# A change to a kernel

A Trainium2 kernel in Tile for eight cores. Each change is traced through the code before it is run; then its result is given, and at the end why.

## The inputs

From the reference program:

~~~python
D_MODEL = 1024
BATCH = 1
SEQ = 256
DEPTH = 1
HEAD_DIM = 64
NSA_HEADS = 8
NSA_KV_GROUPS = 2
NSA_REP = NSA_HEADS // NSA_KV_GROUPS
CMP_BLOCK = 32
CMP_STRIDE = 16
CMP_HIDDEN = 128
SLC_BLOCK = 64
SLC_TOP = 16
NSA_WINDOW = 512
NSA_QBLOCK = 64
FORCE_SCORE = 1.0e4
DIL_CONFIGS = ((128, 1), (512, 4), (2048, 16))
DIL_GROUPS = 3
DIL_HEADS_PER_GROUP = 4
DIL_HEADS = DIL_GROUPS * DIL_HEADS_PER_GROUP
DIL_QBLOCK = 128
D_FF = 2816
CONV_WIDTH = 3
RMS_EPS = 1e-6
NEG_INF = -1e30
D_IN = (NSA_HEADS * HEAD_DIM + 6 * NSA_KV_GROUPS * HEAD_DIM + 3 * NSA_HEADS
        + 3 * DIL_HEADS * HEAD_DIM + 2 * D_MODEL)
kernel_name = "hybrid_nsa_dilated_gated_merge"
_drawn_inputs = setup_float32
def setup_float32(seed: int = 0) -> dict:
    key = jax.random.key(0)
    ks = jax.random.split(key, 20)
    f = jnp.float32
    dh = HEAD_DIM
    def nrm(k, shape, scale):
        return jax.random.normal(k, shape, f) * scale
    return {
        "x": jax.random.normal(ks[0], (BATCH, SEQ, D_MODEL), f),
        "g_mix": 1.0 + nrm(ks[1], (DEPTH, D_MODEL), 0.01),
        "w_in": nrm(ks[2], (DEPTH, D_MODEL, D_IN), D_MODEL ** -0.5),
        "pe_cmp_k": nrm(ks[3], (DEPTH, CMP_BLOCK, dh), 0.1),
        "w_cmp_k1": nrm(ks[4], (DEPTH, CMP_BLOCK * dh, CMP_HIDDEN), (CMP_BLOCK * dh) ** -0.5),
        "w_cmp_k2": nrm(ks[5], (DEPTH, CMP_HIDDEN, dh), CMP_HIDDEN ** -0.5),
        "pe_cmp_v": nrm(ks[6], (DEPTH, CMP_BLOCK, dh), 0.1),
        "w_cmp_v1": nrm(ks[7], (DEPTH, CMP_BLOCK * dh, CMP_HIDDEN), (CMP_BLOCK * dh) ** -0.5),
        "w_cmp_v2": nrm(ks[8], (DEPTH, CMP_HIDDEN, dh), CMP_HIDDEN ** -0.5),
        "w_proj_nsa": nrm(ks[9], (DEPTH, NSA_HEADS * dh, D_MODEL), (NSA_HEADS * dh) ** -0.5),
        "w_proj_dil": nrm(ks[10], (DEPTH, DIL_HEADS_PER_GROUP * dh, D_MODEL), (DIL_HEADS_PER_GROUP * dh) ** -0.5),
        "w_out": nrm(ks[11], (DEPTH, D_MODEL, D_MODEL), D_MODEL ** -0.5),
        "g_ffn": 1.0 + nrm(ks[12], (DEPTH, D_MODEL), 0.01),
        "w_up": nrm(ks[13], (DEPTH, D_MODEL, 2 * D_FF), D_MODEL ** -0.5),
        "conv_w": nrm(ks[14], (DEPTH, CONV_WIDTH, D_FF), CONV_WIDTH ** -0.5),
        "conv_b": nrm(ks[15], (DEPTH, D_FF), 0.01),
        "w_down": nrm(ks[16], (DEPTH, D_FF, D_MODEL), D_FF ** -0.5),
        "g_final": 1.0 + nrm(ks[17], (D_MODEL,), 0.01),
    }
def setup_float32(seed=0):
    import zlib
    import numpy as np
    out = dict(_drawn_inputs(seed))
    spreads = {}
    factors = {'g_mix': 8.0,
     'pe_cmp_k': 8.0,
     'pe_cmp_v': 9.743,
     'g_ffn': 30.866,
     'conv_b': 41.613,
     'g_final': 33.064}
    for name, (base, spread) in spreads.items():
        noise = np.random.default_rng([zlib.crc32(name.encode()), seed]).standard_normal(out[name].shape)
        drawn = base * np.exp(spread * noise) if base else spread * noise
        out[name] = __import__('jax').numpy.asarray(drawn.astype(out[name].dtype))
    for name, factor in factors.items():
        out[name] = (out[name] * factor).astype(out[name].dtype)
    return out
def setup_inputs():
    return {k: jnp.asarray(v).astype(jnp.bfloat16) for k, v in setup_float32(0).items()}
~~~

## The kernel

This version passes the check below. Parts that the changes do not touch are left out, as marked.

~~~python
import ml_dtypes
import numpy as np
import concourse.bass as bass
from concourse import mybir
BF = mybir.dt.bfloat16
FH = mybir.dt.float16
F32 = mybir.dt.float32
ACTF = mybir.ActivationFunctionType
ALU = mybir.AluOpType
AX = mybir.AxisListType
GROUPS = [list(range(8))]
BIG = 1.0e30
EPS = 1e-6
DIL = ((128, 1), (512, 4), (2048, 16))
DBASE = 1304
def input_shard_spec():
    ax = ("core_a", "core_b", "hbm")
    return {
        "w_cmp_k1": (None, ax[1:], None),
        "w_cmp_v1": (None, ax[1:], None),
        "pe_cmp_k": (None, ax[1:], None),
        "pe_cmp_v": (None, ax[1:], None),
# ... lines 23 to 48 left out
    tab = np.zeros((8, 128, 20), np.float32)
# ... lines 50 to 62 left out
def kernel(tc, ins, outs):
    nc = tc.nc
    V, A, T, G, S = nc.vector, nc.scalar, nc.tensor, nc.gpsimd, nc.sync
# ... lines 66 to 72 left out
    pid = S.partition_id()
# ... lines 74 to 81 left out
    gg_v = pid_v // 4
    coff_v = (pid_v % 4) * 8
    with tc.sbuf_pool(name="sb", bufs=1) as sb, tc.psum_pool(name="ps", bufs=1) as psp:
        def st(name, shape, dt=BF):
            return sb.tile(shape, dt, name=name)
        def ps(shape, dt=F32, tag="ps", bufs=5):
            return psp.tile(shape, dt, name=tag, tag=tag, bufs=bufs)
        def ld(name, shape, src, dt=BF, eng=S):
            t = st(name, shape, dt)
            eng.dma_start(out=t[:], in_=src)
            return t
# ... lines 93 to 95 left out
        S.dma_start(out=x_sb[:, 0, :], in_=xin[:, 0, :])
        A.dma_start(out=x_sb[:, 1, :], in_=xin[:, 1, :])
# ... lines 98 to 101 left out
        idh = ld("idh", [128, 128], idh_d[:, :], FH, A)
        gmix_b = ld("gmix_b", [128, 8], ins["g_mix"][0].rearrange("(p k) -> p k", p=128), BF, A)
        wcb = st("wcb", [128, 8, 2, 64])
        S.dma_start(out=wcb[:, :, 0, :], in_=win[:, :, bass.ds(512 + gg * 64, 64)])
        S.dma_start(out=wcb[:, :, 1, :], in_=win[:, :, bass.ds(640 + gg * 64, 64)])
        tab = ld("tab", [128, 20], tab_d[bass.ds(pid, 1), :, :].rearrange("o p c -> (o p) c"), F32)
# ... lines 108 to 116 left out
        wk = ld("wk", [128, 8, 64], win[:, :, bass.ds(768 + ss * 256 + gg * 64, 64)])
# ... lines 118 to 122 left out
        S.dma_start(out=md[:], in_=md_d[bass.ds(ss, 1), :, :, :].rearrange("o p g k -> (o p) g k"))
        w2 = {n: ld("w2" + n, [128, 64], ins[f"w_cmp_{n}2"][0]) for n in "kv"}
        mcmp = ld("mcmp", [128, 2, 32], mcmp_d[:, :, :])
        def after(dma, what):
            tc.add_manual_dep(dma.ins, what.ins.name, mybir.DependencyInfo(mybir.DependencyClass.Sync, mybir.DependencyReason.DATA),
                              reason="late load")
        wvg = st("wvg", [128, 8, 134])
        wm = st("wm", [128, 8, 2, 128])
        cwr = st("cwr", [4, 352])
        wup = st("wup", [128, 8, 2, 352])
        wupi = ins["w_up"][0].rearrange("(k p) c -> p k c", p=128)
        def load_wup(h, j):
            return S.dma_start(out=wup[:, 2 * h:2 * h + 2, j, :], in_=wupi[:, 2 * h:2 * h + 2, bass.ds(2816 * j + pid * 352, 352)])
        wo = st("wo", [128, 8, 128])
        wo_src = ins["w_out"][0].rearrange("(p k) c -> p k c", p=128)
        def loads_mid(what):
            late = []
            def lda(t, src):
                late.append(S.dma_start(out=t, in_=src))
            lda(wvg[:, :, 128:134], win[:, :, bass.ds(1280 + pp * 6, 6)])
            lda(wvg[:, :, 0:64], win[:, :, bass.ds(896 + ss * 256 + gg * 64, 64)])
            lda(wvg[:, :, 64:128], win[:, :, bass.ds(DBASE + 2048 + pp * 64, 64)])
            for j in (1, 0):
                for h in range(2):
                    lda(wm[:, 4 * h:4 * h + 4, j, :], win[:, 4 * h:4 * h + 4, bass.ds(3608 + 1024 * j + pid * 128, 128)])
            wdl = st("wdl", [64, 4, 128])
            wna = st("wna", [128, 4, 128])
            gffn_b = st("gffn_b", [128, 1])
            lda(gffn_b[:], ins["g_ffn"][0].rearrange("(p o) -> p o", o=1))
            lda(cwr[0:3, :], ins["conv_w"][0])
            lda(cwr[3:4, :], ins["conv_b"][:, :])
            lda(wdl[:], ins["w_proj_dil"][0].rearrange("(k p) c -> p k c", p=64))
            lda(wna[:], ins["w_proj_nsa"][0].rearrange("(k p) c -> p k c", p=128))
            for h in range(2):
                lda(wo[:, 4 * h:4 * h + 4, :], wo_src[:, 4 * h:4 * h + 4, :])
            late.append(load_wup(0, 0))
            late.append(load_wup(1, 0))
            for d in late:
                after(d, what)
            return wdl, wna, gffn_b
        GC = st("GC", [128, 8, 30], F32)
        GD = st("GD", [64, 8, 256], FH)
# ... lines 165 to 168 left out
        GS = st("GS", [128, 8, 2], F32)
        G4 = [st(f"G4_{i}", [128, 8, 256]) for i in range(2)] + [st(f"G4_{2 + t}", [128, 6, 128]) for t in range(2)]
        GF = [st(f"GF_{t}", [128, 8, 1], F32) for t in range(2)]
        G5 = [st(f"G5_{t}", [128, 8, 128]) for t in range(2)]
        every = [GC, GD, G1b, *G1, *G2, *G3, GS, *G4, *GF, *G5]
        with tc.collective(replica_groups=GROUPS, shared_outs=[e[:] for e in every], sems=len(every)) as cc:
            sems = iter(cc.sems)
            def gather(dst, payload):
                sem = next(sems)
                cc.remote_dma_broadcast_einops(dst[:], payload, remote_sem=sem, repeat="R p f -> S p R f")
                cc.wait_inc(sem, 16, acquire=[dst[:]])
            def gather_rows(dst, payload, k):
                sem = next(sems)
                cc.remote_dma_broadcast_einops(dst[:], payload, remote_sem=sem, repeat="R (a k) f -> S (R a) k f", sizes={"k": k})
                cc.wait_inc(sem, 16, acquire=[dst[:]])
            def a2a(dst, payload):
                sem = next(sems)
                cc.remote_dma_broadcast_einops(dst[:], payload, remote_sem=sem, rearrange="R P S F -> S P R F")
                cc.wait_inc(sem, 16, acquire=[dst[:]])
            def warm(n, src, w=256, tag="ps"):
                j = ps([128, 256], tag=tag, bufs=5 if tag == "ps" else 1)
                for _ in range(n):
                    T.matmul(j[:, 0:w], src[:, 0:128], src[:, 0:w], start=True, stop=True)
            E = mybir.EngineType
# ... lines 193 to 206 left out
            gmix = st("gmix", [128, 8], F32)
            Vp = st("Vp", [128, 2, 4, 192], FH)
            hdk = st("hdk", [128, 32])
            hdv = st("hdv", [128, 4, 32])
            ones = st("ones", [128, 128])
            onesh = st("onesh", [128, 128], FH)
            dg = st("dg", [128, 5, 128], FH)
            usb = st("usb", [128, 3, 258])
            z8 = st("z8", [128, 8], F32)
# ... lines 216 to 236 left out
                    pt = [ps([128, 5, 128], tag="sd", bufs=1), ps([128, 3, 128])]
                    dv = [(0, 5, pt[0])]
                else:
                    pt = [ps([128, 4, 128]), ps([128, 3, 128]), ps([128, 1, 128], tag="acc", bufs=1)]
# ... lines 241 to 255 left out
            G.memset(usb[:, :, 0:2], 0.0)
            def proj(out_ap, w_of_k):
                for t in range(2):
                    for k in range(8):
                        T.matmul(out_ap[:, t * 128:(t + 1) * 128], w_of_k(k), hT[t][:, k, :], start=(t == 0 and k == 0),
                                 stop=(t == 1 and k == 7), skip_group_check=True)
            def projh(out_ap, w_of_k, t):
                for k in range(8):
                    T.matmul(out_ap, w_of_k(k), hT[t][:, k, :], start=(k == 0), stop=(k == 7))
            X = st("X", [128, 8, 15], FH)
# ... lines 266 to 269 left out
            def hidden():
                for kv in range(2):
                    r = slice(64 * kv, 64 * kv + 64)
                    ph = ps([128, 15])
                    for l in range(8):
                        T.matmul(ph[:], w1[r, l, :], X[r, l, :], start=(l == 0), stop=(l == 7))
                    A.activation(payc[:, 15 * kv:15 * kv + 15], ph[:], ACTF.Copy)
                gather(GC, payc[:])
            def blk_mm(j):
                pb = [ps([128, 128]) for t in range(2)]
                for t in range(2):
                    projh(pb[t][:], lambda k: wblk[:, k, j * 128:(j + 1) * 128], t)
                return pb
            def blk_out(j, pb):
                last = None
                for hh in range(2):
                    r = slice(64 * hh, 64 * hh + 64)
                    s0, s1 = (pb[t][r, :].rearrange("p (o f) -> p o f", o=1).to_broadcast([64, 2, 128]) for t in range(2))
                    A.activation(payd[:, j, hh, :, 0:128], s0, ACTF.Copy, scale=tab[r, 12:13])
                    last = V.tensor_scalar(payd[:, j, hh, :, 128:256], s1, tab[r, 12:13], None, ALU.mult)
                return last
# ... lines 291 to 302 left out
            wdl, wna, gffn_b = loads_mid(gate)
            G.memset(Vp[:], 0.0)
            G.memset(ones[:], 1.0 / 1024)
            G.memset(onesh[:], 1.0)
            sps = [ps([128, 2, 128 * (t + 1)]) for t in range(2)]
            def bias(t):
                n = 128 * (t + 1)
                for i in range(2):
                    T.matmul(sps[t][:, i, :], dg[:, i, :], mc[:, 256 - n:256], start=(i == 0), stop=False, skip_group_check=True)
            pk = ps([64, 256])
            proj(pk[:], lambda k: wk[:, k, :])
            kT = st("kT", [64, 256], FH)
            A.activation(kT[:], pk[:], ACTF.Copy)
            z = st("z", [128, 2, 15], F32)
            V.tensor_reduce(z[:], GC[:, bass.ds(gg_v * 4, 4), :].rearrange("p r (a b) -> p a b r", a=2), AX.X, ALU.add)
            z2 = st("z2", [128, 2, 15], F32)
            V.tensor_tensor(z2[:], z[:], z[:], ALU.mult)
            V.tensor_scalar(z2[:], z2[:], 0.044715, 1.0, ALU.mult, ALU.add)
            V.tensor_tensor(z2[:], z2[:], z[:], ALU.mult)
            Q = [st(f"Q{t}", [64, 2, 128], FH) for t in range(2)]
            nm = [st(f"nm{t}", [128, 2], F32) for t in range(2)]
            P = [st(f"P{t}", [128, 2, 128 * (t + 1)], FH) for t in range(2)]
            l = [st(f"l{t}", [128, 2], F32) for t in range(2)]
            for t in range(2):
                pq = ps([128, 128])
                projh(pq[:], lambda k: wq[:, k, :], t)
                bias(t)
                for i in range(2):
                    A.activation(Q[t][:, i, :], pq[64 * i:64 * i + 64, :], ACTF.Copy, scale=0.125)
            A.activation(z2[:], z2[:], ACTF.Tanh, scale=0.7978845608028654)
            for t in range(2):
                n = 128 * (t + 1)
                for i in range(2):
                    T.matmul(sps[t][:, i, :], Q[t][:, i, :], kT[:, :n], start=False, stop=True, skip_group_check=True)
                V.tensor_reduce(nm[t][:], sps[t][:], AX.X, ALU.max, negate=True)
                if t == 0:
                    V.scalar_tensor_tensor(hdk[:, 0:15], z2[:, 0, :], 1.0, z[:, 0, :], ALU.add, ALU.mult)
            sd = ps([128, 3, 256], tag="sd", bufs=1)
            def dbias(g):
                T.matmul(sd[:, g, :], dg[:, 2 + g, :], md[:, g, :], start=(g != 1), stop=False, skip_group_check=True)
            for g in range(3):
                dbias(g)
            for g in range(3):
                T.matmul(sd[:, g, :], GD[:, g, bass.ds(ss_pe * 128, 128)], GD[:, 3 + g, :], start=False, stop=True, skip_group_check=True)
            pkc = ps([64, 32])
            T.matmul(pkc[:], w2["k"][:], hdk[:], start=True, stop=True)
            kcT = st("kcT", [64, 32], FH)
            for t in range(2):
                for i in range(2):
                    A.activation(P[t][:, i, :], sps[t][:, i, :], ACTF.Exp, bias=nm[t][:, i:i + 1], accum_out=l[t][:, i:i + 1])
                if t == 0:
                    A.activation(kcT[:], pkc[:], ACTF.Copy, scale=0.5)
            pg = ps([128, 2, 6])
            for t in range(2):
                for k in range(8):
                    T.matmul(pg[:, t, :], hT[t][:, k, :], wvg[:, k, 128:134], start=(k == 0), stop=(k == 7), skip_group_check=True)
            tg = st("tg", [128, 2, 6], F32)
            A.activation(tg[:], pg[:], ACTF.Tanh, scale=0.5)
            sc = ps([128, 4, 32])
            for j in range(4):
                T.matmul(sc[:, j, :], dg[:, j // 2, :], mcmp[:, j % 2, :], start=(j == 0), stop=False, skip_group_check=True)
            for j in range(4):
                T.matmul(sc[:, j, :], Q[j % 2][:, j // 2, :], kcT[:], start=False, stop=True, skip_group_check=True)
            pvt = ps([128, 2, 2, 64], FH)
            for b in range(2):
                for g in range(2):
                    T.transpose(pvt[:, b, g, :], GD[:, 6 + g, b * 128:(b + 1) * 128], idh[0:64, 0:64])
            vc_s = st("vc_s", [128, 64])
            gw = st("gw", [128, 2, 2], F32)
            gcm = st("gcm", [128, 2, 2], F32)
            G.tensor_scalar(gw[:], tg[:, :, bass.ds(1 + ss_g, 4)][:, :, 0:4:3], 1.0, 0.5, ALU.add, ALU.mult)
            G.tensor_scalar(gcm[:].rearrange("p i t -> p t i"), tg[:, :, 0:6:3], 1.0, None, ALU.add)
            G.tensor_tensor(gcm[:].rearrange("p i t -> p (i t)"), gcm[:].rearrange("p i t -> p (i t)"), tab[:, 8:12], ALU.mult)
            pvs = []
            for t in range(2):
                pv = ps([128, 128])
                pvs.append(pv)
                for k in range(8):
                    T.matmul(pv[:], hT[t][:, k, :], wvg[:, k, 0:128], start=(k == 0), stop=(k == 7))
            nmd = st("nmd", [128, 1], F32)
            r = [st(f"r{t}", [128, 2], F32) for t in range(2)]
            mcx = st("mcx", [128, 4], F32)
            sc_s = st("sc_s", [128, 4, 32], F32)
            sc_e = st("sc_e", [128, 4, 32], F32)
            V.tensor_reduce(nmd[:], sd[:], AX.XY, ALU.max, negate=True)
            Pd = st("Pd", [128, 3, 256], FH)
            ld_ = st("ld_", [128, 1], F32)
            A.activation(Pd[:], sd[:], ACTF.Exp, bias=nmd[:], accum_out=ld_[:])
            for t in range(2):
                V.reciprocal(r[t][:], l[t][:])
            V.tensor_reduce(mcx[:], sc[:], AX.X, ALU.max)
            V.tensor_tensor(sc_s[:], sc[:], mcx[:].rearrange("p (a o) -> p a o", o=1).to_broadcast([128, 4, 32]), ALU.subtract)
            A.activation(sc_e[:], sc_s[:], ACTF.Exp)
            A.activation(Vp[:, :, 1:3, 64:128], pvt[:], ACTF.Copy)
            for t in range(2):
                A.activation(Vp[:, t, 0:4:3, 64:128], pvs[t][:].rearrange("p (a b) -> p a b", a=2), ACTF.Copy)
            D = [st(f"D{t}", [128, 2, 128], FH) for t in range(2)]
            PT = [st(f"PT{t}", [128, 2, 128 * (t + 1)], FH) for t in range(2)]
            def nsa_d(t, eng):
                for i in range(2):
                    eng.tensor_scalar(D[t][:, i, :], idh[:], r[t][:, i:i + 1], gw[:, t, i:i + 1], ALU.mult, ALU.mult)
            nsa_d(1, G)
            nsa_d(0, V)
            V.reciprocal(ld_[:], ld_[:])
            Dd = st("Dd", [128, 128], FH)
            V.tensor_scalar(Dd[:], idh[:], ld_[:], None, ALU.mult)
            lc = st("lc", [128, 4], F32)
            V.tensor_reduce(lc[:], sc_e[:], AX.X, ALU.add)
            V.scalar_tensor_tensor(hdv[:, :, 0:15], z2[:, 1:2, :].to_broadcast([128, 4, 15]), 1.0,
                                   z[:, 1:2, :].to_broadcast([128, 4, 15]), ALU.add, ALU.mult)
            V.reciprocal(lc[:], lc[:])
            Pc = st("Pc", [128, 4, 32], FH)
            sg = st("sg", [128, 2, 256], F32)
            pzs = {}
            def merge_mm(j, ts=(0, 1), ks=range(8)):
                if j not in pzs:
                    pzs[j] = ps([128, 256])
                for t in ts:
                    for k in ks:
                        T.matmul(pzs[j][:, t * 128:(t + 1) * 128], wm[:, k, j, :], hT[t][:, k, :], start=(t == 0 and k == 0),
                                 stop=(t == 1 and k == 7), skip_group_check=True)
                return pzs[j]
            def merge_act(j, pz):
                A.activation(sg[:, j, :], pz[:], ACTF.Tanh, scale=0.5)
                G.tensor_scalar(sg[:, j, :], sg[:, j, :], 1.0, 0.5, ALU.add, ALU.mult)
            pps = {}
            def nsa_p(t):
                pps[t] = ps([128, 2, 128]) if t == 0 else ps([128, 4, 128], tag="sd", bufs=1)
                for i in range(2):
                    for b in range(t + 1):
                        T.matmul(pps[t][:, i * (t + 1) + b, :], P[t][:, i, b * 128:(b + 1) * 128], D[t][:, i, :],
                                 start=True, stop=True, skip_group_check=True)
            def nsa_pv(t):
                for i in range(2):
                    for b in range(t + 1):
                        T.matmul(O_ps[t][:], Vp[:, b, 0, 64 - 64 * i:192 - 64 * i],
                                 PT[t][:, i, b * 128:(b + 1) * 128], start=(i == 0 and b == 0), stop=False, skip_group_check=True)
            O_ps = [ps([128, 128], tag="acc", bufs=1)]
            nsa_p(0)
            merge_mm(1, (0,), range(4))
            ppd = [ps([128, 2, 256]), ps([128, 1, 256])]
            for g in range(3):
                for b in range(2):
                    T.matmul(ppd[g // 2][:, g % 2, b * 128:(b + 1) * 128], Pd[:, g, b * 128:(b + 1) * 128], Dd[:], start=True, stop=True,
                             skip_group_check=True)
            nsa_p(1)
            pvc = ps([128, 64])
            T.matmul(pvc[:], hdv[:].rearrange("p a b -> p (a b)"), w2["v"][:], start=True, stop=True)
            merge_mm(1, (0,), range(4, 8))
            A.activation(PT[0][:], pps[0][:], ACTF.Copy)
            PTd = [st(f"PTd{g}", [128, 2, 128], FH) for g in range(3)]
            V.tensor_copy(PTd[0][:].rearrange("p a b -> p (a b)"), ppd[0][:, 0, :])
            V.tensor_tensor(lc[:], lc[:], gcm[:].rearrange("p a b -> p (a b)"), ALU.mult)
            V.tensor_tensor(Pc[:], sc_e[:], lc[:].rearrange("p (a o) -> p a o", o=1).to_broadcast([128, 4, 32]), ALU.mult)
            V.tensor_copy(PTd[1][:].rearrange("p a b -> p (a b)"), ppd[0][:, 1, :])
            A.activation(vc_s[:], pvc[:], ACTF.Copy)
            VC = st("VC", [128, 2, 2, 64])
            G.tensor_tensor(VC[:], vc_s[:].rearrange("p (a b c) -> p a b c", a=1, b=1).to_broadcast([128, 2, 2, 64]),
                            tab[:, 13:17].rearrange("p (a b c) -> p a b c", a=2, b=2).to_broadcast([128, 2, 2, 64]), ALU.mult)
            A.activation(PTd[2][:].rearrange("p a b -> p (a b)"), ppd[1][:, 0, :], ACTF.Copy)
            A.activation(PT[1][:].rearrange("p i (b q) -> p (i b) q", b=2), pps[1][:], ACTF.Copy)
            nsa_pv(0)
            ptc = ps([128, 128], FH)
            T.transpose(ptc[:], Pc[:].rearrange("p a b -> p (a b)"), idh[:])
            PTc = st("PTc", [128, 128], FH)
            V.tensor_copy(PTc[:], ptc[:])
            Od = ps([64, 128])
            for n, g in enumerate((0, 2, 1)):
                for b in range(2):
                    T.matmul(Od[:], Vp[:, b, 1 + g, 64:128], PTd[g][:, b, :], start=(n == 0 and b == 0), stop=(n == 2 and b == 1))
            pay1b = st("pay1b", [64, 128])
            A.activation(pay1b[:], Od[:], ACTF.Copy)
            gather(G1b, pay1b[:])
            O_ps.append(ps([128, 128]))
            T.matmul(O_ps[0][:], VC[:, 0, :, :], PTc[:], start=False, stop=True, skip_group_check=True)
            nsa_pv(1)
            T.matmul(O_ps[1][:], VC[:, 1, :, :], PTc[:], start=False, stop=True, skip_group_check=True)
            pay1 = [st(f"pay1_{t}", [128, 128]) for t in range(2)]
            V.tensor_copy(pay1[0][:], O_ps[0][:])
            gather(G1[0], pay1[0][:])
            gate = A.activation(pay1[1][:], O_ps[1][:], ACTF.Copy)
            gather(G1[1], pay1[1][:])
            pz1 = merge_mm(1, (1,))
            merge_act(1, pz1)
            pz0 = merge_mm(0)
            merge_act(0, pz0)
            A.activation(dmy[:, 2:3], sg[:, 0, 0:1], ACTF.Gelu_apprx_tanh)
            for h, j in ((2, 0), (3, 0), (0, 1), (1, 1)):
                after(load_wup(h, j), gate)
            gffn = st("gffn", [128, 1], F32)
            G.tensor_copy(gffn[:], gffn_b[:])
            mb = st("mb", [128, 256], F32)
            ma = st("ma", [128, 256], F32)
# ... lines 496 to 502 left out
            for t in range(2):
                h = slice(t * 128, t * 128 + 128)
                ya = ps([128, 128])
                for R in range(8):
                    T.matmul(ya[:], wna[:, R // 2, :], G1[t][:, R, :], start=(R == 0), stop=(R == 7))
                V.tensor_tensor(ma[:, h], ya[:], sg[:, 0, h], ALU.mult)
                gate2 = V.tensor_tensor(mixed[t][:], ma[:, h], mb[:, h], ALU.add)
                gather_rows(G2[t], mixed[t][:], 8)
            for h, j in ((2, 1), (3, 1)):
                after(load_wup(h, j), gate2)
            pcw = ps([128, 3, 4])
            for i in range(3):
                src = cwr[:, 0:256].rearrange("q (c two) -> q two c", two=2)[:, i, :] if i < 2 else cwr[:, 256:352]
# ... lines 516 to 532 left out
            for t in range(2):
                for R in range(8):
                    T.matmul(x1p[t][:], wo[:, R, :], G2[t][:, R, :], start=False, stop=(R == 7), skip_group_check=True)
                V.tensor_scalar(pay3[t][:], x1p[t][:], gffn[:], None, ALU.mult)
                gather(G3[t], pay3[t][:])
                A.activation(sq1[:, t * 128:(t + 1) * 128], x1p[t][:], ACTF.Square)
            warm(9, mixed[1], 128)
            for t in range(2):
                T.matmul(psq[:, t:t + 1], sq1[:, t * 128:(t + 1) * 128], ones[:, 0:1], start=True, stop=True)
                A.activation(x1T[:, t * 128:(t + 1) * 128], x1p[t][:], ACTF.Copy)
            gate = V.tensor_scalar(pays[:], psq[:], EPS / 8, None, ALU.add)
            gather(GS, pays[:])
            y = [ps([128, 128], tag="acc", bufs=1), ps([128, 128], tag="sd", bufs=1)]
# ... lines 546 to 565 left out
            Rb = st("Rb", [128, 256], F32)
            def wsl(i, k, j):
                if i < 2:
                    return wup[:, k, j, 0:256].rearrange("p (c two) -> p two c", two=2)[:, i, :]
                return wup[:, k, j, 256:352]
            M = (128, 128, 96)
            up, gp, cp = {}, {}, {}
            def mm3(o, i, j, ts=(0, 1), own=False):
                for t in ts:
                    for k in range(8):
                        T.matmul(o[:M[i], t * 128:(t + 1) * 128], wsl(i, k, j), G3[t][:, k, :],
                                 start=((own or t == 0) and k == 0), stop=((own or t == 1) and k == 7), skip_group_check=True)
            def do_u(i):
                V.tensor_tensor(usb[:M[i], i, 2:258], up[i][:M[i], :], Rb[:M[i], :], ALU.mult)
            def do_conv(i):
                cp[i] = ps([128, 256])
                m = M[i]
                for j in range(3):
                    T.matmul(cp[i][:m, :], cdg[:m, 3 * i + j, :m], usb[:m, i, j:j + 256], start=(j == 0), stop=(j == 2))
            ge = [st(f"ge{i}", [128, 256], F32) for i in range(3)]
            gr = [st(f"gr{i}", [128, 256], F32) for i in range(3)]
            act = [st(f"act{i}", [128, 256]) for i in range(3)]
            def do_gr(i, h=slice(0, 256)):
                V.tensor_tensor(gr[i][:M[i], h], gp[i][:M[i], h], Rb[:M[i], h], ALU.mult)
            def do_act(i, h=slice(0, 256)):
                m = M[i]
                A.activation(ge[i][:m, h], cp[i][:m, h], ACTF.Gelu_apprx_tanh, bias=cw[:m, i, 3:4])
                V.tensor_tensor(act[i][:m, h], gr[i][:m, h], ge[i][:m, h], ALU.mult)
            def act_v(i):
                do_gr(i)
                do_act(i)
                gather(G4[i], act[i][:])
            for i in range(3):
                up[i] = ps([128, 256])
                if i < 2:
                    gp[i] = ps([128, 256])
                if i == 0:
                    mm3(up[0], 0, 0, (0,))
                    mm3(gp[0], 0, 1, (0,))
                    mm3(up[0], 0, 0, (1,))
                    mm3(gp[0], 0, 1, (1,))
                    for t in range(2):
                        T.matmul(rb_ps[:, t * 128:(t + 1) * 128], onesh[:], D2[:, t, :], start=True, stop=True)
                    V.tensor_copy(Rb[:], rb_ps[:])
                    do_u(0)
                elif i == 1:
                    mm3(up[1], 1, 0)
                    do_conv(0)
                    do_gr(0)
                    do_u(1)
                    do_act(0)
                    gather(G4[0], act[0][:])
                    mm3(gp[1], 1, 1)
                    do_conv(1)
                    act_v(1)
                else:
                    mm3(up[2], 2, 0)
                    do_u(2)
            gpt = [ps([128, 256]) for t in range(2)]
            for t in range(2):
                h = slice(t * 128, t * 128 + 128)
# ... lines 627 to 662 left out
            def fnorm(t):
                V.scalar_tensor_tensor(j8[:, t, :], GF[t][:, :, 0], EPS / 8, z8[:], ALU.add, ALU.add, accum_out=sf[:, 2 * t:2 * t + 1])
                A.activation(sf[:, 2 * t + 1:2 * t + 2], sf[:, 2 * t:2 * t + 1], ACTF.Sqrt)
            def fout(t, h):
                c = slice(512 * h, 512 * h + 512)
                V.tensor_scalar(fin[:, t, c].rearrange("p (r c) -> p r c", r=4), G5[t][:, 4 * h:4 * h + 4, :], sr[:, t:t + 1], None, ALU.mult)
                S.dma_start(out=out[0, t * 128:(t + 1) * 128, c], in_=fin[:, t, c])
# ... lines 670 to 679 left out
~~~

## The check

Each version is built for the chip and then run in the instruction-level simulator with its race detector on. The run must end, and the outputs must be finite and agree with the reference within bounds. A version can fail by a data race, a semaphore race, a deadlock, NaN or inf, wrong values, a read of memory that it has not written, or a refusal by the build. The simulator fills memory that was never written with NaN and refuses most reads of bytes that still belong to an earlier tile. Tile gives a tile its slot at its first write; tiles of one tag take their slots in the order in which the code first writes them, while other ready work may be reordered; a deadlock over slots is found when the kernel is built.

## Change 1, to the kernel above

~~~diff
--- before.py
+++ after.py
@@ -129,10 +129,13 @@
         wvg = st("wvg", [128, 8, 134])
         wm = st("wm", [128, 8, 2, 128])
         cwr = st("cwr", [4, 352])
-        wup = st("wup", [128, 8, 2, 352])
+        wupA = st("wupA", [128, 8, 2, 256])
+        wupB = st("wupB", [128, 8, 2, 96])
         wupi = ins["w_up"][0].rearrange("(k p) c -> p k c", p=128)
-        def load_wup(h, j):
-            return S.dma_start(out=wup[:, 2 * h:2 * h + 2, j, :], in_=wupi[:, 2 * h:2 * h + 2, bass.ds(2816 * j + pid * 352, 352)])
+        def load_a(h, j):
+            return S.dma_start(out=wupA[:, 4 * h:4 * h + 4, j, :], in_=wupi[:, 4 * h:4 * h + 4, bass.ds(2816 * j + pid * 352, 256)])
+        def load_b(j):
+            return S.dma_start(out=wupB[:, :, j, :], in_=wupi[:, :, bass.ds(2816 * j + 256 + pid * 352, 96)])
         wo = st("wo", [128, 8, 128])
         wo_src = ins["w_out"][0].rearrange("(p k) c -> p k c", p=128)
         def loads_mid(what):
@@ -153,10 +156,6 @@
             lda(cwr[3:4, :], ins["conv_b"][:, :])
             lda(wdl[:], ins["w_proj_dil"][0].rearrange("(k p) c -> p k c", p=64))
             lda(wna[:], ins["w_proj_nsa"][0].rearrange("(k p) c -> p k c", p=128))
-            for h in range(2):
-                lda(wo[:, 4 * h:4 * h + 4, :], wo_src[:, 4 * h:4 * h + 4, :])
-            late.append(load_wup(0, 0))
-            late.append(load_wup(1, 0))
             for d in late:
                 after(d, what)
             return wdl, wna, gffn_b
@@ -208,6 +207,7 @@
             Vp = st("Vp", [128, 2, 4, 192], FH)
             hdk = st("hdk", [128, 32])
             hdv = st("hdv", [128, 4, 32])
+            hdvf = st("hdvf", [128, 15], F32)
             ones = st("ones", [128, 128])
             onesh = st("onesh", [128, 128], FH)
             dg = st("dg", [128, 5, 128], FH)
@@ -304,114 +304,129 @@
             G.memset(Vp[:], 0.0)
             G.memset(ones[:], 1.0 / 1024)
             G.memset(onesh[:], 1.0)
-            sps = [ps([128, 2, 128 * (t + 1)]) for t in range(2)]
+            sps = [None, None]
             def bias(t):
                 n = 128 * (t + 1)
+                sps[t] = ps([128, 2, n])
                 for i in range(2):
                     T.matmul(sps[t][:, i, :], dg[:, i, :], mc[:, 256 - n:256], start=(i == 0), stop=False, skip_group_check=True)
-            pk = ps([64, 256])
-            proj(pk[:], lambda k: wk[:, k, :])
-            kT = st("kT", [64, 256], FH)
-            A.activation(kT[:], pk[:], ACTF.Copy)
-            z = st("z", [128, 2, 15], F32)
-            V.tensor_reduce(z[:], GC[:, bass.ds(gg_v * 4, 4), :].rearrange("p r (a b) -> p a b r", a=2), AX.X, ALU.add)
-            z2 = st("z2", [128, 2, 15], F32)
-            V.tensor_tensor(z2[:], z[:], z[:], ALU.mult)
-            V.tensor_scalar(z2[:], z2[:], 0.044715, 1.0, ALU.mult, ALU.add)
-            V.tensor_tensor(z2[:], z2[:], z[:], ALU.mult)
             Q = [st(f"Q{t}", [64, 2, 128], FH) for t in range(2)]
+            kT = [st(f"kT{t}", [64, 128], FH) for t in range(2)]
             nm = [st(f"nm{t}", [128, 2], F32) for t in range(2)]
             P = [st(f"P{t}", [128, 2, 128 * (t + 1)], FH) for t in range(2)]
             l = [st(f"l{t}", [128, 2], F32) for t in range(2)]
-            for t in range(2):
+            r = [st(f"r{t}", [128, 2], F32) for t in range(2)]
+            def k_proj(t):
+                pk = ps([64, 128])
+                projh(pk[:], lambda k: wk[:, k, :], t)
+                A.activation(kT[t][:], pk[:], ACTF.Copy)
+            def q_mm(t):
                 pq = ps([128, 128])
                 projh(pq[:], lambda k: wq[:, k, :], t)
-                bias(t)
+                return pq
+            def q_out(t, pq):
                 for i in range(2):
                     A.activation(Q[t][:, i, :], pq[64 * i:64 * i + 64, :], ACTF.Copy, scale=0.125)
-            A.activation(z2[:], z2[:], ACTF.Tanh, scale=0.7978845608028654)
-            for t in range(2):
-                n = 128 * (t + 1)
+            def score(t):
                 for i in range(2):
-                    T.matmul(sps[t][:, i, :], Q[t][:, i, :], kT[:, :n], start=False, stop=True, skip_group_check=True)
-                V.tensor_reduce(nm[t][:], sps[t][:], AX.X, ALU.max, negate=True)
-                if t == 0:
-                    V.scalar_tensor_tensor(hdk[:, 0:15], z2[:, 0, :], 1.0, z[:, 0, :], ALU.add, ALU.mult)
+                    for b in range(t + 1):
+                        T.matmul(sps[t][:, i, b * 128:(b + 1) * 128], Q[t][:, i, :], kT[b][:], start=False, stop=(b == t), skip_group_check=True)
+            def pexp(t, i):
+                A.activation(P[t][:, i, :], sps[t][:, i, :], ACTF.Exp, bias=nm[t][:, i:i + 1], accum_out=l[t][:, i:i + 1])
+            k_proj(0)
+            pq = q_mm(0)
+            bias(0)
+            q_out(0, pq)
+            z = st("z", [128, 2, 15], F32)
+            z2 = st("z2", [128, 2, 15], F32)
+            V.tensor_reduce(z[:], GC[:, bass.ds(gg_v * 4, 4), :].rearrange("p r (a b) -> p a b r", a=2), AX.X, ALU.add)
+            k_proj(1)
+            score(0)
+            V.tensor_tensor(z2[:], z[:], z[:], ALU.mult)
+            V.tensor_scalar(z2[:], z2[:], 0.044715, 1.0, ALU.mult, ALU.add)
+            V.tensor_reduce(nm[0][:], sps[0][:], AX.X, ALU.max, negate=True)
+            V.tensor_tensor(z2[:], z2[:], z[:], ALU.mult)
             sd = ps([128, 3, 256], tag="sd", bufs=1)
-            def dbias(g):
+            for g in range(3):
                 T.matmul(sd[:, g, :], dg[:, 2 + g, :], md[:, g, :], start=(g != 1), stop=False, skip_group_check=True)
             for g in range(3):
-                dbias(g)
-            for g in range(3):
                 T.matmul(sd[:, g, :], GD[:, g, bass.ds(ss_pe * 128, 128)], GD[:, 3 + g, :], start=False, stop=True, skip_group_check=True)
+            pexp(0, 0)
+            A.activation(z2[:], z2[:], ACTF.Tanh, scale=0.7978845608028654)
+            pexp(0, 1)
+            V.scalar_tensor_tensor(hdk[:, 0:15], z2[:, 0, :], 1.0, z[:, 0, :], ALU.add, ALU.mult)
+            nmd = st("nmd", [128, 1], F32)
+            V.tensor_reduce(nmd[:], sd[:], AX.XY, ALU.max, negate=True)
+            pq = q_mm(1)
+            bias(1)
+            q_out(1, pq)
             pkc = ps([64, 32])
             T.matmul(pkc[:], w2["k"][:], hdk[:], start=True, stop=True)
             kcT = st("kcT", [64, 32], FH)
-            for t in range(2):
-                for i in range(2):
-                    A.activation(P[t][:, i, :], sps[t][:, i, :], ACTF.Exp, bias=nm[t][:, i:i + 1], accum_out=l[t][:, i:i + 1])
-                if t == 0:
-                    A.activation(kcT[:], pkc[:], ACTF.Copy, scale=0.5)
-            pg = ps([128, 2, 6])
-            for t in range(2):
-                for k in range(8):
-                    T.matmul(pg[:, t, :], hT[t][:, k, :], wvg[:, k, 128:134], start=(k == 0), stop=(k == 7), skip_group_check=True)
-            tg = st("tg", [128, 2, 6], F32)
-            A.activation(tg[:], pg[:], ACTF.Tanh, scale=0.5)
+            A.activation(kcT[:], pkc[:], ACTF.Copy, scale=0.5)
             sc = ps([128, 4, 32])
             for j in range(4):
                 T.matmul(sc[:, j, :], dg[:, j // 2, :], mcmp[:, j % 2, :], start=(j == 0), stop=False, skip_group_check=True)
+            score(1)
+            V.reciprocal(r[0][:], l[0][:])
+            V.tensor_reduce(nm[1][:], sps[1][:], AX.X, ALU.max, negate=True)
             for j in range(4):
                 T.matmul(sc[:, j, :], Q[j % 2][:, j // 2, :], kcT[:], start=False, stop=True, skip_group_check=True)
+            Pd = st("Pd", [128, 3, 256], FH)
+            ld_ = st("ld_", [128, 1], F32)
+            A.activation(Pd[:], sd[:], ACTF.Exp, bias=nmd[:], accum_out=ld_[:])
             pvt = ps([128, 2, 2, 64], FH)
             for b in range(2):
                 for g in range(2):
                     T.transpose(pvt[:, b, g, :], GD[:, 6 + g, b * 128:(b + 1) * 128], idh[0:64, 0:64])
-            vc_s = st("vc_s", [128, 64])
+            pvs = []
+            for t in range(2):
+                pv = ps([128, 134])
+                pvs.append(pv)
+                for k in range(8):
+                    T.matmul(pv[:], hT[t][:, k, :], wvg[:, k, :], start=(k == 0), stop=(k == 7))
+            mcx = st("mcx", [128, 4], F32)
+            sc_s = st("sc_s", [128, 4, 32], F32)
+            sc_e = st("sc_e", [128, 4, 32], F32)
+            V.tensor_reduce(mcx[:], sc[:], AX.X, ALU.max)
+            V.reciprocal(ld_[:], ld_[:])
+            Dd = st("Dd", [128, 128], FH)
+            V.tensor_scalar(Dd[:], idh[:], ld_[:], None, ALU.mult)
+            V.tensor_tensor(sc_s[:], sc[:], mcx[:].rearrange("p (a o) -> p a o", o=1).to_broadcast([128, 4, 32]), ALU.subtract)
+            G.tensor_tensor(hdvf[:], z2[:, 1, :], z[:, 1, :], ALU.mult)
+            G.tensor_tensor(hdvf[:], hdvf[:], z[:, 1, :], ALU.add)
+            G.tensor_copy(hdv[:, :, 0:15], hdvf[:].rearrange("p (o f) -> p o f", o=1).to_broadcast([128, 4, 15]))
+            pexp(1, 0)
+            tg = st("tg", [128, 2, 6], F32)
+            for t in range(2):
+                A.activation(tg[:, t, :], pvs[t][:, 128:134], ACTF.Tanh, scale=0.5)
+            pexp(1, 1)
+            A.activation(Vp[:, :, 1:3, 64:128], pvt[:], ACTF.Copy)
+            A.activation(sc_e[:], sc_s[:], ACTF.Exp)
+            V.reciprocal(r[1][:], l[1][:])
             gw = st("gw", [128, 2, 2], F32)
             gcm = st("gcm", [128, 2, 2], F32)
             G.tensor_scalar(gw[:], tg[:, :, bass.ds(1 + ss_g, 4)][:, :, 0:4:3], 1.0, 0.5, ALU.add, ALU.mult)
-            G.tensor_scalar(gcm[:].rearrange("p i t -> p t i"), tg[:, :, 0:6:3], 1.0, None, ALU.add)
-            G.tensor_tensor(gcm[:].rearrange("p i t -> p (i t)"), gcm[:].rearrange("p i t -> p (i t)"), tab[:, 8:12], ALU.mult)
-            pvs = []
-            for t in range(2):
-                pv = ps([128, 128])
-                pvs.append(pv)
-                for k in range(8):
-                    T.matmul(pv[:], hT[t][:, k, :], wvg[:, k, 0:128], start=(k == 0), stop=(k == 7))
-            nmd = st("nmd", [128, 1], F32)
-            r = [st(f"r{t}", [128, 2], F32) for t in range(2)]
-            mcx = st("mcx", [128, 4], F32)
-            sc_s = st("sc_s", [128, 4, 32], F32)
-            sc_e = st("sc_e", [128, 4, 32], F32)
-            V.tensor_reduce(nmd[:], sd[:], AX.XY, ALU.max, negate=True)
-            Pd = st("Pd", [128, 3, 256], FH)
-            ld_ = st("ld_", [128, 1], F32)
-            A.activation(Pd[:], sd[:], ACTF.Exp, bias=nmd[:], accum_out=ld_[:])
-            for t in range(2):
-                V.reciprocal(r[t][:], l[t][:])
-            V.tensor_reduce(mcx[:], sc[:], AX.X, ALU.max)
-            V.tensor_tensor(sc_s[:], sc[:], mcx[:].rearrange("p (a o) -> p a o", o=1).to_broadcast([128, 4, 32]), ALU.subtract)
-            A.activation(sc_e[:], sc_s[:], ACTF.Exp)
-            A.activation(Vp[:, :, 1:3, 64:128], pvt[:], ACTF.Copy)
-            for t in range(2):
-                A.activation(Vp[:, t, 0:4:3, 64:128], pvs[t][:].rearrange("p (a b) -> p a b", a=2), ACTF.Copy)
             D = [st(f"D{t}", [128, 2, 128], FH) for t in range(2)]
             PT = [st(f"PT{t}", [128, 2, 128 * (t + 1)], FH) for t in range(2)]
             def nsa_d(t, eng):
                 for i in range(2):
                     eng.tensor_scalar(D[t][:, i, :], idh[:], r[t][:, i:i + 1], gw[:, t, i:i + 1], ALU.mult, ALU.mult)
-            nsa_d(1, G)
-            nsa_d(0, V)
-            V.reciprocal(ld_[:], ld_[:])
-            Dd = st("Dd", [128, 128], FH)
-            V.tensor_scalar(Dd[:], idh[:], ld_[:], None, ALU.mult)
-            lc = st("lc", [128, 4], F32)
-            V.tensor_reduce(lc[:], sc_e[:], AX.X, ALU.add)
-            V.scalar_tensor_tensor(hdv[:, :, 0:15], z2[:, 1:2, :].to_broadcast([128, 4, 15]), 1.0,
-                                   z[:, 1:2, :].to_broadcast([128, 4, 15]), ALU.add, ALU.mult)
-            V.reciprocal(lc[:], lc[:])
-            Pc = st("Pc", [128, 4, 32], FH)
+            nsa_d(0, G)
+            G.tensor_scalar(gcm[:].rearrange("p i t -> p t i"), tg[:, :, 0:6:3], 1.0, None, ALU.add)
+            G.tensor_tensor(gcm[:].rearrange("p i t -> p (i t)"), gcm[:].rearrange("p i t -> p (i t)"), tab[:, 8:12], ALU.mult)
+            pps = {}
+            def nsa_p(t):
+                pps[t] = ps([128, 2, 128]) if t == 0 else ps([128, 4, 128], tag="sd", bufs=1)
+                for i in range(2):
+                    for b in range(t + 1):
+                        T.matmul(pps[t][:, i * (t + 1) + b, :], P[t][:, i, b * 128:(b + 1) * 128], D[t][:, i, :],
+                                 start=True, stop=True, skip_group_check=True)
+            def nsa_pv(t):
+                for i in range(2):
+                    for b in range(t + 1):
+                        T.matmul(O_ps[t][:], Vp[:, b, 0, 64 - 64 * i:192 - 64 * i],
+                                 PT[t][:, i, b * 128:(b + 1) * 128], start=(i == 0 and b == 0), stop=False, skip_group_check=True)
             sg = st("sg", [128, 2, 256], F32)
             pzs = {}
             def merge_mm(j, ts=(0, 1), ks=range(8)):
@@ -425,47 +440,36 @@
             def merge_act(j, pz):
                 A.activation(sg[:, j, :], pz[:], ACTF.Tanh, scale=0.5)
                 G.tensor_scalar(sg[:, j, :], sg[:, j, :], 1.0, 0.5, ALU.add, ALU.mult)
-            pps = {}
-            def nsa_p(t):
-                pps[t] = ps([128, 2, 128]) if t == 0 else ps([128, 4, 128], tag="sd", bufs=1)
-                for i in range(2):
-                    for b in range(t + 1):
-                        T.matmul(pps[t][:, i * (t + 1) + b, :], P[t][:, i, b * 128:(b + 1) * 128], D[t][:, i, :],
-                                 start=True, stop=True, skip_group_check=True)
-            def nsa_pv(t):
-                for i in range(2):
-                    for b in range(t + 1):
-                        T.matmul(O_ps[t][:], Vp[:, b, 0, 64 - 64 * i:192 - 64 * i],
-                                 PT[t][:, i, b * 128:(b + 1) * 128], start=(i == 0 and b == 0), stop=False, skip_group_check=True)
-            O_ps = [ps([128, 128], tag="acc", bufs=1)]
-            nsa_p(0)
-            merge_mm(1, (0,), range(4))
             ppd = [ps([128, 2, 256]), ps([128, 1, 256])]
-            for g in range(3):
+            for g in (0, 2, 1):
                 for b in range(2):
                     T.matmul(ppd[g // 2][:, g % 2, b * 128:(b + 1) * 128], Pd[:, g, b * 128:(b + 1) * 128], Dd[:], start=True, stop=True,
                              skip_group_check=True)
-            nsa_p(1)
+            PTd = [st(f"PTd{g}", [128, 2, 128], FH) for g in range(3)]
+            V.tensor_copy(PTd[0][:].rearrange("p a b -> p (a b)"), ppd[0][:, 0, :])
+            A.activation(PTd[2][:].rearrange("p a b -> p (a b)"), ppd[1][:, 0, :], ACTF.Copy)
+            nsa_d(1, V)
+            V.tensor_copy(PTd[1][:].rearrange("p a b -> p (a b)"), ppd[0][:, 1, :])
+            for t in range(2):
+                A.activation(Vp[:, t, 0:4:3, 64:128], pvs[t][:, 0:128].rearrange("p (a b) -> p a b", a=2), ACTF.Copy)
+            lc = st("lc", [128, 4], F32)
+            Pc = st("Pc", [128, 4, 32], FH)
+            V.tensor_reduce(lc[:], sc_e[:], AX.X, ALU.add)
+            V.reciprocal(lc[:], lc[:])
+            V.tensor_tensor(lc[:], lc[:], gcm[:].rearrange("p a b -> p (a b)"), ALU.mult)
+            V.tensor_tensor(Pc[:], sc_e[:], lc[:].rearrange("p (a o) -> p a o", o=1).to_broadcast([128, 4, 32]), ALU.mult)
             pvc = ps([128, 64])
             T.matmul(pvc[:], hdv[:].rearrange("p a b -> p (a b)"), w2["v"][:], start=True, stop=True)
-            merge_mm(1, (0,), range(4, 8))
-            A.activation(PT[0][:], pps[0][:], ACTF.Copy)
-            PTd = [st(f"PTd{g}", [128, 2, 128], FH) for g in range(3)]
-            V.tensor_copy(PTd[0][:].rearrange("p a b -> p (a b)"), ppd[0][:, 0, :])
-            V.tensor_tensor(lc[:], lc[:], gcm[:].rearrange("p a b -> p (a b)"), ALU.mult)
-            V.tensor_tensor(Pc[:], sc_e[:], lc[:].rearrange("p (a o) -> p a o", o=1).to_broadcast([128, 4, 32]), ALU.mult)
-            V.tensor_copy(PTd[1][:].rearrange("p a b -> p (a b)"), ppd[0][:, 1, :])
+            vc_s = st("vc_s", [128, 64])
             A.activation(vc_s[:], pvc[:], ACTF.Copy)
             VC = st("VC", [128, 2, 2, 64])
             G.tensor_tensor(VC[:], vc_s[:].rearrange("p (a b c) -> p a b c", a=1, b=1).to_broadcast([128, 2, 2, 64]),
                             tab[:, 13:17].rearrange("p (a b c) -> p a b c", a=2, b=2).to_broadcast([128, 2, 2, 64]), ALU.mult)
-            A.activation(PTd[2][:].rearrange("p a b -> p (a b)"), ppd[1][:, 0, :], ACTF.Copy)
+            nsa_p(1)
             A.activation(PT[1][:].rearrange("p i (b q) -> p (i b) q", b=2), pps[1][:], ACTF.Copy)
-            nsa_pv(0)
-            ptc = ps([128, 128], FH)
-            T.transpose(ptc[:], Pc[:].rearrange("p a b -> p (a b)"), idh[:])
-            PTc = st("PTc", [128, 128], FH)
-            V.tensor_copy(PTc[:], ptc[:])
+            O_ps = [ps([128, 128], tag="acc", bufs=1)]
+            nsa_p(0)
+            A.activation(PT[0][:], pps[0][:], ACTF.Copy)
             Od = ps([64, 128])
             for n, g in enumerate((0, 2, 1)):
                 for b in range(2):
@@ -473,8 +477,13 @@
             pay1b = st("pay1b", [64, 128])
             A.activation(pay1b[:], Od[:], ACTF.Copy)
             gather(G1b, pay1b[:])
+            ptc = ps([128, 128], FH)
+            T.transpose(ptc[:], Pc[:].rearrange("p a b -> p (a b)"), idh[:])
+            PTc = st("PTc", [128, 128], FH)
+            V.tensor_copy(PTc[:], ptc[:])
+            nsa_pv(0)
+            T.matmul(O_ps[0][:], VC[:, 0, :, :], PTc[:], start=False, stop=True, skip_group_check=True)
             O_ps.append(ps([128, 128]))
-            T.matmul(O_ps[0][:], VC[:, 0, :, :], PTc[:], start=False, stop=True, skip_group_check=True)
             nsa_pv(1)
             T.matmul(O_ps[1][:], VC[:, 1, :, :], PTc[:], start=False, stop=True, skip_group_check=True)
             pay1 = [st(f"pay1_{t}", [128, 128]) for t in range(2)]
@@ -482,13 +491,15 @@
             gather(G1[0], pay1[0][:])
             gate = A.activation(pay1[1][:], O_ps[1][:], ACTF.Copy)
             gather(G1[1], pay1[1][:])
-            pz1 = merge_mm(1, (1,))
+            pz1 = merge_mm(1)
             merge_act(1, pz1)
             pz0 = merge_mm(0)
             merge_act(0, pz0)
             A.activation(dmy[:, 2:3], sg[:, 0, 0:1], ACTF.Gelu_apprx_tanh)
-            for h, j in ((2, 0), (3, 0), (0, 1), (1, 1)):
-                after(load_wup(h, j), gate)
+            for h in range(2):
+                after(S.dma_start(out=wo[:, 4 * h:4 * h + 4, :], in_=wo_src[:, 4 * h:4 * h + 4, :]), gate)
+            for h in range(2):
+                after(load_a(h, 0), gate)
             gffn = st("gffn", [128, 1], F32)
             G.tensor_copy(gffn[:], gffn_b[:])
             mb = st("mb", [128, 256], F32)
@@ -508,8 +519,7 @@
                 V.tensor_tensor(ma[:, h], ya[:], sg[:, 0, h], ALU.mult)
                 gate2 = V.tensor_tensor(mixed[t][:], ma[:, h], mb[:, h], ALU.add)
                 gather_rows(G2[t], mixed[t][:], 8)
-            for h, j in ((2, 1), (3, 1)):
-                after(load_wup(h, j), gate2)
+            after(load_a(0, 1), gate2)
             pcw = ps([128, 3, 4])
             for i in range(3):
                 src = cwr[:, 0:256].rearrange("q (c two) -> q two c", two=2)[:, i, :] if i < 2 else cwr[:, 256:352]
@@ -533,9 +543,12 @@
             for t in range(2):
                 for R in range(8):
                     T.matmul(x1p[t][:], wo[:, R, :], G2[t][:, R, :], start=False, stop=(R == 7), skip_group_check=True)
-                V.tensor_scalar(pay3[t][:], x1p[t][:], gffn[:], None, ALU.mult)
+                gate3 = V.tensor_scalar(pay3[t][:], x1p[t][:], gffn[:], None, ALU.mult)
                 gather(G3[t], pay3[t][:])
                 A.activation(sq1[:, t * 128:(t + 1) * 128], x1p[t][:], ACTF.Square)
+            after(load_a(1, 1), gate3)
+            for j in range(2):
+                after(load_b(j), gate3)
             warm(9, mixed[1], 128)
             for t in range(2):
                 T.matmul(psq[:, t:t + 1], sq1[:, t * 128:(t + 1) * 128], ones[:, 0:1], start=True, stop=True)
@@ -566,8 +579,8 @@
             Rb = st("Rb", [128, 256], F32)
             def wsl(i, k, j):
                 if i < 2:
-                    return wup[:, k, j, 0:256].rearrange("p (c two) -> p two c", two=2)[:, i, :]
-                return wup[:, k, j, 256:352]
+                    return wupA[:, k, j, :].rearrange("p (c two) -> p two c", two=2)[:, i, :]
+                return wupB[:, k, j, :]
             M = (128, 128, 96)
             up, gp, cp = {}, {}, {}
             def mm3(o, i, j, ts=(0, 1), own=False):
@@ -595,32 +608,27 @@
                 do_gr(i)
                 do_act(i)
                 gather(G4[i], act[i][:])
-            for i in range(3):
-                up[i] = ps([128, 256])
-                if i < 2:
-                    gp[i] = ps([128, 256])
-                if i == 0:
-                    mm3(up[0], 0, 0, (0,))
-                    mm3(gp[0], 0, 1, (0,))
-                    mm3(up[0], 0, 0, (1,))
-                    mm3(gp[0], 0, 1, (1,))
-                    for t in range(2):
-                        T.matmul(rb_ps[:, t * 128:(t + 1) * 128], onesh[:], D2[:, t, :], start=True, stop=True)
-                    V.tensor_copy(Rb[:], rb_ps[:])
-                    do_u(0)
-                elif i == 1:
-                    mm3(up[1], 1, 0)
-                    do_conv(0)
-                    do_gr(0)
-                    do_u(1)
-                    do_act(0)
-                    gather(G4[0], act[0][:])
-                    mm3(gp[1], 1, 1)
-                    do_conv(1)
-                    act_v(1)
-                else:
-                    mm3(up[2], 2, 0)
-                    do_u(2)
+            up[0] = ps([128, 256])
+            up[1] = ps([128, 256])
+            for t in range(2):
+                mm3(up[0], 0, 0, (t,))
+                mm3(up[1], 1, 0, (t,))
+            for t in range(2):
+                T.matmul(rb_ps[:, t * 128:(t + 1) * 128], onesh[:], D2[:, t, :], start=True, stop=True)
+            V.tensor_copy(Rb[:], rb_ps[:])
+            do_u(0)
+            do_u(1)
+            gp[0] = ps([128, 256])
+            mm3(gp[0], 0, 1)
+            do_conv(0)
+            act_v(0)
+            gp[1] = ps([128, 256])
+            mm3(gp[1], 1, 1)
+            do_conv(1)
+            act_v(1)
+            up[2] = ps([128, 256])
+            mm3(up[2], 2, 0)
+            do_u(2)
             gpt = [ps([128, 256]) for t in range(2)]
             for t in range(2):
                 h = slice(t * 128, t * 128 + 128)
~~~

### Trace

1. The hunks in order.
   - `wup` becomes `wupA` [128,8,2,256] and `wupB` [128,8,2,96], with loaders `load_a` and `load_b`.
   - `loads_mid` loses the two `wo` loads and two `wup` loads.
   - `hdvf` [128,15] F32 is new.
   - The attention section is reordered. `kT` and `sps` are made per token half, the gate columns join `pvs` as [128,134], `hdv` is built on GpSimd, and the `nsa_d` engines swap. This touches tags "ps" (5 slots), "sd" (1) and "acc" (1).
   - `ptc`/`PTc` and `nsa_pv(0)` move after the `G1b` gather, and `merge_mm(1)` becomes one call.
   - `wo` and `load_a(h, 0)` go behind `gate`, `load_a(0, 1)` behind `gate2`, and the remaining loads behind `gate3`.
   - `wsl` reads the new tiles, and the FFN loop is unrolled in another order.

2. Do the weight loads cover every byte read? `load_a(h, j)` writes k = 4h..4h+3. The calls are (0,0), (1,0), (0,1) and (1,1), so all eight k and both j are written. `load_b(0)` and `load_b(1)` write `wupB`. For pid 7 and j=1 the B source ends at 2816+256+2464+96 = 5632, exactly the width 2*2816. For i=0 and 1, `wsl` takes alternate columns of 256, giving 128; for i=2 it takes 96. These equal the old columns 0:256 and 256:352. Every printed read sits after its load in the code, so Tile orders it. Per partition, 8192+3072 = 11264 bytes equals the old `wup`.

3. Can a late load close a cycle on the Sync queue? Each `after` edge goes from an instruction traced earlier (`gate`, `gate2`, or `gate3` of t=1) to a DMA traced later. `wo` is first read, in the printed lines, in the `x1p` matmuls with `G2`, after its load. `gate3` depends on `wo`, `G2` and `gffn`, none of them loaded behind `gate3`. `up[0]` needs only the j=0 A loads, which hang on `gate`. All edges run forward, so no cycle forms.

4. Can the "ps" slots deadlock in attention? The first-write order is pk0, pq0, sps0, pk1, pq1, sps1, pkc, sc, pvt, pv0, pv1, ppd0, ppd1, pvc, pps0, Od, ptc, O_ps[1], pz1, pz0. At each first write, count the tiles whose last access is traced later.
   - At pq1, sps0 is finished, because `pexp(0, 1)` precedes it.
   - At sc, pkc has already been copied to `kcT`, so sps1 and sc are held.
   - At pv1, the held tiles are sps1, sc, pvt, pv0 and pv1: five, the whole pool. The earlier ones release through instructions that need nothing later.
   - At ppd1, sps1 (`pexp(1, 1)`), sc (`sc_s`) and pvt (the `Vp` copy) are finished. pv0, pv1, ppd0 and ppd1 make four.
   - At pvc, the `Vp` copies and `PTd` copies are already traced, so only pvc is held.
   
   The peak of five fits.

5. Do "sd" and "acc" release? `sd` is last read by the `Pd` exponential, traced well before `nsa_p(1)` writes the next "sd" tile. `O_ps[0]` takes "acc" and is read by `pay1[0]` before `y` takes it. Nothing in that chain waits on a later tile.

6. Are the PSUM accumulate bits right? For `sps[1]`, [128,2,256] F32 is 2048 bytes, one bank. The bias with i=0 has start=True and clears the bank; the bias with i=1 finds clear bits and overwrites. `score(1)` then adds at columns 0:128 and 128:256 of each i, all of which have their bits set. Block b=0 carries stop=False and is never closed by a stop. The Trainium skill says `last_mm` behaves as flag 0, and these calls carry `skip_group_check=True`, so the sums stand.

7. Is the reordered `ppd` safe? g=0 and g=1 share `ppd[0]`, and g=1's start clears bits but not g=0's data, as the Trainium skill's PSUM page states. The copy of g=0 is traced after both, and Tile serializes engines on one bank, so no collision arises. `mm3(up[0])` and `mm3(up[1])` alternate per t but live in separate tiles; for t=1 start is False, and columns 128:256 are clear from the t=0 start, so the first write there overwrites.

8. Are the split keys equal in value? `kT[b]` holds the projection of token half b, and `score(t)` writes block b for b ≤ t. For t=0 that is one block of 128; for t=1 it is two. That matches `kT[:, :n]`. `nm[t]` precedes `pexp(t, i)`, and `l[t]` is complete before `r[t]`: both `accum_out` columns are traced before each reciprocal.

9. Does the GpSimd rewrite of `hdv` compute the same? z2*z + z equals (z2+1)*z in F32, then is cast to bf16 by the copy. All operands are SBUF, so no PSUM reaches GpSimd. Each step stays on its own partitions, so the warning about Q7 cores reading another core's partitions does not apply. `z2` has had its Tanh, and the write covers `hdv[:, :, 0:15]` as before. The filling of columns 15:32 is in lines left out.

10. Are the gates right? `pvs[t][:, 128:134]` is `hT[t]` times `wvg[:, k, 128:134]`, the former `pg`. `tg` is filled for both t before `gw` and `gcm` read it. `nsa_d(1, V)` follows `r[1]` and `gw`; `nsa_d(0, G)` follows `r[0]`. `D`, `idh`, `r` and `gw` are SBUF. `idh`, the only tensor input, has pointer scalars starting at partition 0 too, so the Vector hang condition does not arise.

11. Does the moved output tail read anything early? `Od` needs `Vp` and the three `PTd`, all traced before. `PTc` is made before the VC matmul. `nsa_pv(0)` starts `O_ps[0]`, then VC adds with start=False. Gathers are still called G1b, G1[0], G1[1] and later G4[0], G4[1], so `next(sems)` hands out the same semaphores.

12. Does the FFN hold too many slots? The order up to `gpt` is up0, up1, rb_ps (its allocation and tag are left out), gp0, cp0, gp1, cp1, up2. `do_u(0)` and `do_u(1)` are traced before gp0, so both up tiles are finished there. gp0 and cp0 end in `act_v(0)` before gp1. At rb_ps at most three are held. `do_conv(i)` follows `do_u(i)`, and `act_v(i)` follows gp and cp.

13. No fault is found. The riskiest new access is `pvs` of t=1 taking the fifth "ps" slot; it closes because `pexp(1, 1)`, the `sc_s` subtraction and the `pvt` copy all release before the first `ppd` write without needing it. The remaining risk lies in left-out lines that might use the removed names. The forecast is a pass.

Verdict before the run: it passes the check (chance of passing: 86 in 100).

### Result

The version passed the check.

## Why change 1 passed

A near version read memory that it had not written, or went out of bounds:

~~~text
concourse.bass_interp.WorkerFailure: Worker process crashed during simulation: 1 (exit code 1), 2 (exit code 1), 3 (exit code 1), 4 (exit code 1), 5 (exit code 1), 6 (exit code 1), 7 (exit code 1), 8 (exit code 1)
Worker 1 raised RuntimeError: Attempt to read data for psum tensor ps_617 (id: 37) accessed memory that's potentially conflicting with
- ps_544 (line 88, id: 28)
(The other workers' errors are in this exception's `raised`, and on stderr.)
~~~

From that version to this one:

~~~diff
--- before.py
+++ after.py
@@ -492,5 +492,5 @@
             gate = A.activation(pay1[1][:], O_ps[1][:], ACTF.Copy)
             gather(G1[1], pay1[1][:])
-            pz1 = merge_mm(1, (1,))
+            pz1 = merge_mm(1)
             merge_act(1, pz1)
             pz0 = merge_mm(0)
~~~

The easiest place to break it is the first-half columns of the merge tile for `j=1`. The old code filled them in two early calls, `merge_mm(1, (0,), range(4))` and `merge_mm(1, (0,), range(4, 8))`, and left `merge_mm(1, (1,))` for the end. The change deletes both early calls, so the last call must write both halves. `pz1 = merge_mm(1)` does, through the defaults `ts=(0, 1), ks=range(8)`: columns 0:128 and then 128:256, each summed over eight k. `merge_act(1, pz1)` then reads all of `pz[:]`.

The near version differs only in this line. With `merge_mm(1, (1,))`, the t=0 columns are never written, and the t=1 matmuls carry start=False because start needs `t == 0 and k == 0`. `merge_act` then reads columns 0:128, which still belong to the slot's earlier tile. The message says so: a read of psum tensor `ps_617` conflicts with `ps_544`. The message gives only generated names, but this call is the only line that differs from the version that passed, so `ps_617` is this merge tile. The rule, from the check, is that most reads of bytes that still belong to an earlier tile are refused, and this one was. On a chip (not run) those columns would give stale data, and without `first_mm` the other half could accumulate onto old values.

The trace in hindsight. The forecast was right, but no step decided it: step 1 notes "`merge_mm(1)` becomes one call", and no later step checks that both halves of that tile are written. Step 13's "riskiest new access is `pvs` of t=1" misses it; the near run puts the risk in the merge tile. Step 4 holds: five tiles are held at pv1, and at ppd1 the `Vp` copies of `pvs` are still to come, so pv0, pv1, ppd0 and ppd1 make four. Step 9's "equals (z2+1)*z in F32" is true only up to rounding, because the two forms round at different points. Steps 9 and 12 rest partly on left-out lines, for `hdv` columns 15:32 and `rb_ps`. The pass settles the slot doubt at the build and the fill doubt for the simulator only.

To carry over. When a change deletes early partial matmul calls into a PSUM tile, check that the remaining call writes every column the later full-tile read takes, and that its first matmul in the bank still has start=True.
